# A change to a kernel

A Trainium2 kernel in Tile. Each change is traced through the code before it is run; then its result is given, and at the end why.

## The inputs

From the reference program:

~~~python
D_MODEL = 1024
BATCH = 1
SEQ = 1024
DEPTH = 1
ML_WIDTH = D_MODEL
ML_HEADS = 4
ML_HEAD_DIM = ML_WIDTH // ML_HEADS
ML_CHUNK = 128
CONV_WIDTH = 5
DA_WIDTH = D_MODEL
DA_HEADS = 8
DA_V_DIM = DA_WIDTH // DA_HEADS
DA_QK_DIM = DA_V_DIM // 2
Q_BLOCK = 128
ROPE_THETA = 10000.0
NORM_EPS = 1e-6
SEG_SIZES = (ML_WIDTH,) * 5 + (4 * ML_HEADS,) + (DA_WIDTH,) * 4 + (D_MODEL,) * 2
PROJ_WIDTH = sum(SEG_SIZES)
kernel_name = "hybrid_mlstm_diffattn_gated_block"
_drawn_inputs = setup_inputs
def setup_inputs(seed: int = 0) -> dict:
    key = jax.random.key(seed)
    ks = jax.random.split(key, 14)
    f32 = jnp.float32
    x = jax.random.normal(ks[0], (BATCH, SEQ, D_MODEL), f32)
    positions = (jnp.arange(SEQ, dtype=jnp.int32)[None, :]
                 + jax.random.randint(ks[1], (BATCH, 1), 0, 1024, dtype=jnp.int32))
    norm_g = 1.0 + 0.02 * jax.random.normal(ks[2], (DEPTH, D_MODEL), f32)
    w_in = jax.random.normal(ks[3], (DEPTH, D_MODEL, PROJ_WIDTH), f32) * D_MODEL ** -0.5
    zeros_h = jnp.zeros((ML_HEADS,), f32)
    f_off = jnp.linspace(3.0, 6.0, ML_HEADS, dtype=f32)
    gate_offsets = jnp.stack([zeros_h, f_off, zeros_h, f_off])
    ml_gate_b = 0.1 * jax.random.normal(ks[4], (DEPTH, 4, ML_HEADS), f32) + gate_offsets[None]
    ml_conv_w = jax.random.normal(ks[5], (DEPTH, CONV_WIDTH, 2 * ML_WIDTH), f32) * CONV_WIDTH ** -0.5
    ml_norm_g = 1.0 + 0.02 * jax.random.normal(ks[6], (DEPTH, ML_HEADS, ML_HEAD_DIM), f32)
    da_lambda = 0.1 * jax.random.normal(ks[7], (DEPTH, 4, DA_QK_DIM), f32)
    da_subln_g = 1.0 + 0.02 * jax.random.normal(ks[8], (DEPTH, DA_V_DIM), f32)
    gate_b = 0.02 * jax.random.normal(ks[9], (DEPTH, 2, D_MODEL), f32)
    w_branch_a = jax.random.normal(ks[10], (DEPTH, ML_WIDTH, D_MODEL), f32) * ML_WIDTH ** -0.5
    w_branch_b = jax.random.normal(ks[11], (DEPTH, DA_WIDTH, D_MODEL), f32) * DA_WIDTH ** -0.5
    w_out = jax.random.normal(ks[12], (DEPTH, D_MODEL, D_MODEL), f32) * D_MODEL ** -0.5
    final_g = 1.0 + 0.02 * jax.random.normal(ks[13], (D_MODEL,), f32)
    return {"x": x, "positions": positions, "norm_g": norm_g, "w_in": w_in,
            "ml_gate_b": ml_gate_b, "ml_conv_w": ml_conv_w, "ml_norm_g": ml_norm_g,
            "da_lambda": da_lambda, "da_subln_g": da_subln_g, "gate_b": gate_b,
            "w_branch_a": w_branch_a, "w_branch_b": w_branch_b, "w_out": w_out,
            "final_g": final_g}
def setup_inputs(seed=0):
    import zlib
    import numpy as np
    out = dict(_drawn_inputs(seed))
    spreads = {}
    factors = {'norm_g': 4.497, 'ml_norm_g': 8.0, 'da_subln_g': 8.0, 'gate_b': 8.0, 'final_g': 2.741}
    for name, (base, spread) in spreads.items():
        noise = np.random.default_rng([zlib.crc32(name.encode()), seed]).standard_normal(out[name].shape)
        drawn = base * np.exp(spread * noise) if base else spread * noise
        out[name] = __import__('jax').numpy.asarray(drawn.astype(out[name].dtype))
    for name, factor in factors.items():
        out[name] = (out[name] * factor).astype(out[name].dtype)
    return out
~~~

## The kernel

This version passes the check below. Parts that the changes do not touch are left out, as marked.

~~~python
import numpy as np
import concourse.bass as bass
import concourse.tile as tile
from concourse import mybir
from concourse.masks import make_identity
F32 = mybir.dt.float32
F32R = mybir.dt.float32r
I32 = mybir.dt.int32
AF = mybir.ActivationFunctionType
ALU = mybir.AluOpType
AX = mybir.AxisListType
S = 1024
D = 1024
EPS = 1e-6
NH_A, DH = 4, 256
NH_B = 8
L = 256
NC = S // L
NB = L // 128
LAMBDA_INIT = 0.8 - 0.6 * float(np.exp(-0.0))
OFF = dict(aq=0, ak=1024, av=2048, ao=3072, az=4096, ag=5120, bq=5136, bk=6160, bv=7184, bz=8208, ga=9232, gb=10256)
PI = float(np.pi)
def two_pi_parts():
    full = 2.0 * np.pi
    p1 = np.floor(full * 2.0 ** 9) / 2.0 ** 9
    p2 = np.floor((full - p1) * 2.0 ** 21) / 2.0 ** 21
# ... lines 27 to 33 stand in the diff
           PO=1.7, Wh=0.3, W=2.0, STh=2.1, ST=4.9, th=1.8, t=4.1, aq=9.0, outh=6.6, out=14.0, G=18.9)
class Unit:
    __slots__ = ("cost", "fn", "keys", "tag", "hold", "name", "after", "lane")
    def __init__(self, cost, fn, keys=(), tag=None, hold=0.0, name=None, after=(), lane=0):
        self.cost, self.fn, self.keys = cost, fn, keys
        self.tag, self.hold, self.name, self.after, self.lane = tag, hold, name, after, lane
def wide(t):
    return t.rearrange("p k e -> p (k e)").rearrange("p (k e) -> p k e", e=256)
class Weaver:
    def __init__(self):
        self.now, self.free, self.ends, self.banks, self.out, self.coming = 0.0, {}, {}, {}, [], set()
# ... lines 45 to 61 left out
    def add(self, *units):
        for u in units:
            self.put(u)
    def weave(self, *lists):
        lanes = {}
        for i, un in enumerate(lists):
            total, c = sum(u.cost for u in un) or 1.0, 0.0
            for u in un:
                lanes.setdefault((i, u.lane), []).append((c / total, u))
                c += u.cost
        self.coming = {u.name for un in lists for u in un if u.name}
        heads = list(lanes.values())
        while heads:
            best = min(heads, key=lambda l: (max(self.ready(l[0][1]), self.now), l[0][0]))
            u = best.pop(0)[1]
            self.put(u)
            self.coming.discard(u.name)
            heads = [l for l in heads if l]
class Block:
# ... lines 81 to 86 left out
        self.ml, self.opening = False, True
        for n in ("w1", "w2", "wy", "wr"):
            setattr(self, n, _Late(self, "_" + n))
        self.gc = {}
# ... lines 91 to 94 left out
    def tr(self, out, in_):
        k = in_.shape[0]
        self.t.transpose(out, in_, self.ident[0:k, 0:k])
    def rsqrt(self, pool, ssq, scale, bias, name, bufs=1):
# ... lines 99 to 171 left out
        for seg, i in self.pairs[p]:
# ... lines 173 to 178 left out
        _, p, f = key
# ... lines 180 to 186 left out
        H, Lo = t[:, 0:4], t[:, 4:8]
        lo, hi = slice(0, 4), slice(4, 8)
# ... lines 189 to 216 left out
        T = lambda i: (self.TH[i], self.TL[i])
# ... lines 218 to 306 left out
        last = {}
# ... lines 308 to 310 left out
        nxt = 0
# ... lines 312 to 322 left out
    PIECES = 8
    def proj(self, key, half, done, H=None, name=None):
# ... lines 325 to 328 left out
                box["ps"] = self.psA.tile([128, 512], F32, name="pj", tag="pj", bufs=2)
# ... lines 330 to 338 left out
        un = [Unit(MM * step, lambda i=i: piece(i), (key,)) for i in range(self.PIECES)]
        un[-1].name = name
        return un
    def v_units(self, seg, n, done, after=()):
        box = {}
        def piece(s2, g):
            if g == 0:
                box["ps"] = self.psA.tile([128, 2, 256], F32, name="pj", tag="pj", bufs=2)
            ps = box["ps"]
            i, kh, k0 = g // 4, (g // 2) % 2, 2 * (g % 2)
            wH, wL = (wide(x) for x in self.wt[(seg, n, kh)])
            s = 2 * s2 + i
            c = slice((s % 4) * 128, (s % 4) * 128 + 128)
            for k in range(k0, k0 + 2):
                hH, hL = (x[s // 4][:, 4 * kh + k, c] for x in (self.hH, self.hL))
                for m, (l, r) in enumerate(((hH, wH), (hL, wH), (hH, wL))):
                    self.t.matmul(ps[:, i, :], lhsT=l, rhs=r[:, k, :], start=(kh == 0 and k == 0 and m == 0),
                                  stop=(kh == 1 and k == 3 and m == 2))
            if g == 7:
                done(s2, ps)
        return [Unit(6 * TP, lambda s2=s2, g=g: piece(s2, g), ((seg, n, (g // 2) % 2),), after=after)
                for s2 in range(4) for g in range(8)]
# ... lines 361 to 363 left out
        A, q, cp = self.A, self.a, self.const
# ... lines 365 to 371 left out
        A, q, cp = self.A, self.q, self.const
# ... lines 373 to 383 left out
        ps = self.bank("T")
# ... lines 385 to 388 left out
        v, cp = self.v, self.const
        ps = self.bank("T")
# ... lines 391 to 408 left out
        ssq = pool.tile([128, 1], F32, name="ssqx", bufs=2)
        sq = pool.tile([128, D], F32, name="sq", tag="sq", bufs=2)
        self.a.activation(out=sq, in_=x, func=AF.Square, accum_out=ssq)
        rs = self.rsqrt(pool, ssq, 1.0 / D, EPS, f"rs{i}", bufs=2)
# ... lines 413 to 419 left out
    def first_part(self, pool, j):
        k, i = j % 4, j // 4
        if i == 0:
            self.f[k] = pool.tile([128, D], F32, name="f", tag=f"x{k}").rearrange("p (i s) -> p i s", i=2)
        self.a.mul(self.f[k][:, i], self.xps[j], self.g_in[:, j:j + 1])
    def sums(self, pool, k, half):
        v, p, fb = self.v, self.p, lambda x: x.bitcast(F32)
        f, ps, g = self.f[k], self.xps[k + 4 * half], self.g_in[:, k + 4 * half:k + 4 * half + 1]
# ... lines 428 to 431 left out
        t1, t2 = self.t12[:, 0:512], self.t12[:, 512:1024]
# ... lines 433 to 440 left out
        ps = self.bank("T")
# ... lines 442 to 451 left out
    def lam(self, pool):
        v, a = self.v, self.a
        lp = self.lp
        pr = pool.tile([128, 2, 64], F32, name="pr")
        v.tensor_tensor(out=pr, in0=lp[:, 0::2, :], in1=lp[:, 1::2, :], op=ALU.mult)
        sm = pool.tile([128, 2], F32, name="sm")
        v.tensor_reduce(out=sm, in_=pr, axis=AX.X, op=ALU.add)
        v_e = pool.tile([128, 2], F32, name="v_e")
        a.activation(out=v_e, in_=sm, func=AF.Exp)
        self.nlam = self.const.tile([128, 1], F32, name="nlam")
        v.scalar_tensor_tensor(out=self.nlam, in0=v_e[:, 1:2], scalar=-LAMBDA_INIT, in1=v_e[:, 0:1],
                               op0=ALU.add, op1=ALU.subtract)
    def angles(self, pool):
# ... lines 465 to 467 left out
        ps = self.bank("T")
# ... lines 469 to 471 left out
        t3 = lambda n: pool.tile([128, 8, 32], F32, name=n)
        ang, nh, nl, u = t3("ang"), t3("nh"), t3("nl"), t3("u")
# ... lines 474 to 479 left out
        v.tensor_tensor(out=u, in0=u, in1=nh, op=ALU.subtract)
        v.tensor_scalar(out=nl, in0=u, scalar1=magic, scalar2=None, op0=ALU.add)
        v.tensor_scalar(out=nl, in0=nl, scalar1=-magic, scalar2=None, op0=ALU.add)
        for part in two_pi_parts():
            for n in (nh, nl):
                v.scalar_tensor_tensor(out=ang, in0=n, scalar=-part, in1=ang, op0=ALU.mult, op1=ALU.add)
        lim = float(np.nextafter(np.float32(PI), np.float32(0)))
        v.tensor_scalar(out=ang, in0=ang, scalar1=lim, scalar2=-lim, op0=ALU.min, op1=ALU.max)
# ... lines 488 to 493 stand in the diff
        scol = pool.tile([128, 1], F32, name="scol")
        v.memset(scol, 1.0)
        v.memset(scol[0:64], 0.125)
        self.scol = scol
        self.reps = []
        for i, src in enumerate((cs, sn)):
            rep = pool.tile([128, D], F32, name="rep", tag=f"x{4 + i}").rearrange("p (k a b) -> p k a b", k=8, a=4)
            v.tensor_copy(rep, src.unsqueeze(2).broadcast_to([128, 8, 4, 32]))
            self.reps.append(rep)
    def tables(self, i, g):
        if g == 0:
            t = self.tab.tile([128, S], F32, name=("cosT", "sinT")[i])
            setattr(self, ("cosT", "sinT")[i], t)
        dst = getattr(self, ("cosT", "sinT")[i])
        ps = self.bank("T")
        for k in range(4):
            self.tr(ps[:, k * 128:(k + 1) * 128], self.reps[i][:, 4 * g + k].rearrange("p a b -> p (a b)"))
# ... lines 511 to 521 stand in the diff
            X["used"] += w
            return X["sm"][0:64, X["used"] - w:X["used"]]
        def products(half, part):
            if part == 0:
                X["ps"] = self.psA.tile([128, 512], F32, name="pj", tag="pj", bufs=2)
            if half == 0 and part == 0:
                X["gts"] = self.wpool.tile([128, 8, 128], F32, name="gts", tag="raw").rearrange("p k e -> p (k e)")[0:16]
            ps, w = X["ps"], self.wt[("ag",)][0][:, :, 0:48]
# ... lines 530 to 534 left out
            if part == 1:
                gt = X["gts"][:, half * 512:(half + 1) * 512]
# ... lines 537 to 639 left out
    def gate_units(self, seg, i):
        key = ("w_in", OFF[seg] + 128 * i)
        idx = (0 if seg == "ga" else 8) + i
        def done(half, ps):
            t = self.wpool.tile([128, 512], F32, name="gt", tag="gt")
            self.a.activation(out=t, in_=ps, func=AF.Tanh, scale=0.5, bias=self.gbh[:, idx:idx + 1])
            self.q.dma_start(out=self.tg[seg][i][:, half * 512:(half + 1) * 512], in_=t)
        return sum((self.proj(key, half, lambda ps, half=half: done(half, ps)) for half in range(2)), [])
    def da_proj(self, h, st):
        A, v, a, p, q = self.A, self.v, self.a, self.p, self.q
        w1 = self.w1
# ... lines 651 to 658 left out
        def second(half, pb):
# ... lines 660 to 662 left out
            qH = w1.tile([128, 2, 512], F32R, name="qH", tag="qH", bufs=3)
            qL = w1.tile([128, 2, 512], F32R, name="qL", tag="qL", bufs=3)
            st["q", half] = (qH, qL)
            m = st["m"]
            hl = w1.tile([128, 4, 512], F32R, name="hl", tag="hl", bufs=1)
# ... lines 668 to 686 left out
        qk = []
        for half in range(2):
# ... lines 689 to 691 left out
        for half in range(2):
            z[(half + 1) * self.PIECES - 1].after = ((("G", h - 1, half), LAG["G"]),)
        return qk, z
    def da_v(self, n, sts):
        a, v, w1 = self.a, self.v, self.w1
        def done(s2, ps):
            for i, st in enumerate(sts):
                if s2 == 0:
                    st["v"] = tuple(w1.tile([128, 8, 128], F32R, name=f"v{x}", tag=f"v{x}", bufs=3) for x in "HL")
                vH, vL = (x[:, 2 * s2:2 * s2 + 2, :] for x in st["v"])
                src = ps[:, :, 128 * i:128 * i + 128]
# ... lines 703 to 708 stand in the diff
            if t == 0 and j == 0:
                st["Z"] = w1.tile([128, 2, 8], F32, name="Z", tag="Z", bufs=2)
                st["ms"] = w1.tile([128, 8], F32, name="ms", tag="ms", bufs=2)
                st["att"] = w1.tile([128, S], F32, name="att", tag="att", bufs=1)
            qH, qL = st["q", t // 4]
            c = slice((t % 4) * 128, (t % 4) * 128 + 128)
            Z = st["Z"]
            ps = self.bank("S", (128, S))
            for x, first in ((qH, True), (qL, False)):
# ... lines 718 to 732 left out
        def transposes(t, g):
            pt = st["p", t]
            s = slice((t % 2) * 128, (t % 2) * 128 + 128)
            if t % 2 == 0:
                st["pT", t // 2, g] = (w1.tile([128, 4, 256], F32R, name="pH", tag="pH", bufs=2),
                                       w1.tile([128, 4, 256], F32R, name="pL", tag="pL", bufs=2))
            pH, pL = st["pT", t // 2, g]
            ps = self.bank("T", (128, 4, 128))
            for i in range(4):
                self.tr(ps[:, i, :], pt[:, (4 * g + i) * 128:(4 * g + i + 1) * 128])
            a.copy(pH[:, :, s], ps)
            v.tensor_tensor(out=pL[:, :, s], in0=ps, in1=pH[:, :, s].bitcast(F32), op=ALU.subtract)
        def pv(t2, g):
            vH, vL = st["v"]
            if g == 0:
                st["pv"] = self.bank("PV")
            ps = st["pv"]
            pH, pL = st.pop(("pT", t2, g))
            for i in range(4):
                k = 4 * g + i
                for m, (l, r) in enumerate(((vH, pH), (vH, pL), (vL, pH))):
                    self.t.matmul(ps[:, 0:256], lhsT=l[:, k, :], rhs=r[:, i, :], start=(k == 0 and m == 0), stop=(k == 7 and m == 2))
            if g == 1:
                a.copy(st["att"][:, t2 * 256:(t2 + 1) * 256], ps[:, 0:256])
        def squares(t2):
            pt = self.bank("PV")
# ... lines 759 to 765 left out
            if t2 == 3:
# ... lines 767 to 769 left out
                rs = self.rsqrt(w1, st["ms"], 1.0 / 128.0, zz, "rb")
# ... lines 771 to 775 left out
        def finish():
            rs = st["rs"]
# ... lines 778 to 796 left out
        return dict(
            S=lambda t, j: Unit(4 * MM, lambda: scores(t, j), tag="S", hold=LAG["Sh"], name=("S", h, t, j), after=((("qk", h), LAG["qk"]),)),
            T=lambda t, g: Unit(4 * TP, lambda: transposes(t, g), tag="T", hold=LAG["Th"], name=("T", h, t, g),
                                after=((("S", h, t, 1), LAG["T"]),)),
            PV=lambda t2, g: Unit(12 * TP, lambda: pv(t2, g), tag="PV" if g == 0 else None, hold=LAG["PVh"], name=("PV", h, t2, g),
                                  after=((("T", h, 2 * t2 + 1, g), LAG["PV"]),)),
            M=lambda t2: Unit(2 * TP, lambda: squares(t2), tag="PV", hold=LAG["Mh"], name=("M", h, t2),
                              after=((("PV", h, t2, 1), LAG["M"]), (("z", h if t2 == 3 else -1), 0.0))),
            G=lambda half: Unit(0.0, lambda: scale(half), name=("G", h, half)),
            F=lambda: Unit(TP, finish, tag="PV", hold=LAG["Fh"], after=((("M", h, 3), LAG["F"]),)))
    @staticmethod
    def da_cycle(cur, prev, t):
        before = cur if t > 0 else prev
        un = []
# ... lines 811 to 815 left out
        if prev and t in (4, 5):
            un.append(prev["G"](t - 4))
        own = cur if t >= 3 else prev
        pair = ((t - 1) // 2 - 1) % 4
        if own and t % 2 == 1:
            un += [own["PV"](pair, 0), own["PV"](pair, 1)]
        if before:
            un.append(before["T"]((t - 1) % 8, 0))
        if cur:
            un.append(cur["S"](t, 1))
        if prev and t == 3:
            un.append(prev["F"]())
# ... lines 828 to 861 stand in the diff
        row = lambda c: n * NC + c
        loc = {}
        def prep():
            st["gb"] = []
            for d in range(2):
                t = w2.tile([128, S], F32, name=f"gb{d}", tag=f"gb{d}", bufs=1)
                q.dma_start(out=t, in_=self.gg[d, n * NC:(n + 1) * NC, :].rearrange("(o c) t -> o (c t)", o=1)
                            .broadcast_to([128, S]))
                st["gb"].append(t)
            st["ssq"] = w2.tile([128, 8], F32, name="ssq", tag="ssq", bufs=2)
        def weigh(c, d):
            kH = w2.tile([128, NB, DH], F32R, name="kwH", tag="kwH", bufs=1)
            kL = w2.tile([128, NB, DH], F32R, name="kwL", tag="kwL", bufs=1)
            both = 0 < c < NC - 1
            if both and d == 0:
                pt = loc["kn"][:, c - 1]
            else:
                pt = self.bank("T", (128, NB, DH))
# ... lines 880 to 886 stand in the diff
                a.copy(loc["kn"][:, c - 1], pt)
            for b in range(NB):
                w = gc["ws"][:, row(c), b, d:d + 1]
                a.mul(kH[:, b, :], pt[:, b], w)
                v.scalar_tensor_tensor(out=kL[:, b, :], in0=pt[:, b], scalar=w, in1=kH[:, b, :].bitcast(F32),
                                       op0=ALU.mult, op1=ALU.subtract)
            loc["kw"] = (kH, kL)
        def state(c, d, i):
            vH, vL = st["v"]
            kH, kL = loc["kw"]
# ... lines 897 to 903 stand in the diff
            pairs = []
            for b in range(NB):
                s = c * NB + b
                pairs += [(kH[:, b, k], vH[:, s, :]), (kH[:, b, k], vL[:, s, :]), (kL[:, b, k], vH[:, s, :])]
            self.mm(ps[:, 0:DH + 2], pairs)
            if prev is None:
                v.tensor_copy(C[:, i, :], ps[:, 0:DH + 2])
            else:
                v.scalar_tensor_tensor(out=C[:, i, :], in0=prev[:, i, :], scalar=self.dec[:, d, row(c):row(c) + 1],
                                       in1=ps[:, 0:DH + 2], op0=ALU.mult, op1=ALU.add)
        def split(c):
            for d in range(2):
                if (d, c) in ((0, 0), (1, NC - 1)):
                    continue
                C = loc["C", d, c]
                CH = w2.tile([128, 2, DH + 2], F32R, name=f"CH{d}", tag=f"CH{d}", bufs=1)
                CL = w2.tile([128, 2, DH + 2], F32R, name=f"CL{d}", tag=f"CL{d}", bufs=1)
# ... lines 921 to 941 stand in the diff
                pairs = []
# ... lines 943 to 972 stand in the diff
            al = t2("al")
            v.tensor_tensor(out=al, in0=r, in1=si, op=ALU.mult)
            dw = 1 if b == 0 else 0
            Wc = Ws[dw]
            v.tensor_scalar(out=Wc, in0=Wc, scalar1=r[:, dw:dw + 1], scalar2=None, op0=ALU.mult)
# ... lines 978 to 984 stand in the diff
                v.scalar_tensor_tensor(out=h, in0=inter[:, d, 0:DH], scalar=al[:, d:d + 1], in1=h, op0=ALU.mult, op1=ALU.add)
            loc["W", tt] = Wc
            if b == NB - 1 and c < NC - 1:
                split(c + 1)
        def transposes(tt):
            Wc = loc.pop(("W", tt))
            pt = self.bank("T", (128, 4, 128))
            for i in range(NB):
                self.tr(pt[:, i, :], Wc[:, i * 128:(i + 1) * 128])
            WH = w2.tile([128, NB, 128], F32R, name="WH", tag="WH", bufs=2)
            WL = w2.tile([128, NB, 128], F32R, name="WL", tag="WL", bufs=2)
            a.copy(WH, pt[:, 0:NB])
            v.tensor_tensor(out=WL, in0=pt[:, 0:NB], in1=WH.bitcast(F32), op=ALU.subtract)
            loc["WT", tt] = (WH, WL)
        def pv(tt):
            vH, vL = st["v"]
            WH, WL = loc.pop(("WT", tt))
            s = tt // NB * NB
# ... lines 1003 to 1058 stand in the diff
        h, l = slot("H"), slot("L")
        self.a.copy(h, raw)
        self.v.tensor_tensor(out=l, in0=raw, in1=h.bitcast(F32), op=ALU.subtract)
        return h, l
    def slot(self, which, dt=F32R):
        pool, bufs = {"yb": (self.wy, 16), "mb": (self.wy, 8), "r": (self.wr, 16)}[which]
        return pool.tile([128, S], dt, name="sl_" + which, tag=which, bufs=bufs)
    def mix_units(self, seg, st):
# ... lines 1067 to 1076 left out
        def done(i, half, ps):
            c = slice(half * 512, (half + 1) * 512)
            t, m = st["tg"][:, c], st["m", i][:, c]
            if seg == "gb":
                v.scalar_tensor_tensor(out=m, in0=t, scalar=1.0, in1=ps, op0=ALU.add, op1=ALU.mult)
                return
            v.scalar_tensor_tensor(out=t, in0=t, scalar=1.0, in1=ps, op0=ALU.add, op1=ALU.mult)
            v.tensor_tensor(out=m, in0=m, in1=t, op=ALU.add)
            H, Lo = st["mix", i]
            a.mul(H[:, c], m, 0.5)
            v.scalar_tensor_tensor(out=Lo[:, c], in0=m, scalar=0.5, in1=H[:, c].bitcast(F32), op0=ALU.mult, op1=ALU.subtract)
        w = "w_branch_b" if seg == "gb" else "w_branch_a"
        un = []
# ... lines 1090 to 1096 left out
    def load_wo(self, k, st, which):
        row = self.A["w_out"][0][k * 128:(k + 1) * 128, :]
# ... lines 1099 to 1110 left out
    def out_units(self, st):
# ... lines 1112 to 1119 left out
            st["ssq", t] = self.wy.tile([128, 3], F32, name="ssqo", tag="ssqo", bufs=2)
        cuts = lambda t: (0, 512, 1024) if t < 7 else (0, 512, 768, 1024)
        def piece(t, i, g):
# ... lines 1123 to 1128 left out
                st["ps"] = self.psA.tile([128, 512], F32, name="pj", tag="pj", bufs=2)
# ... lines 1130 to 1136 left out
            x, ssq = st["x", t], st["ssq", t]
            v.tensor_tensor(out=x[:, c], in0=ps, in1=x[:, c], op=ALU.add)
            sq = self.wy.tile([128, D], F32, name="sqo", tag="yraw", bufs=2)
# ... lines 1140 to 1148 left out
            if i == n - 1:
                rs = self.rsqrt(self.wy, ssq[:, i:i + 1], 1.0 / D, st["part"], "ro")
# ... lines 1151 to 1155 left out
        un = [Unit(0.0, begin), Unit(0.0, lambda: load(0))]
# ... lines 1157 to 1160 left out
    def build(self):
# ... lines 1162 to 1171 left out
        def banks(name, **b):
            e = enter(name, "psB", space=bass.MemoryType.PSUM)
            return Unit(0.0, lambda: (setattr(self, "banks", b), e.fn()))
        def leave(*names):
            return Unit(0.0, lambda: [opened.pop(name).__exit__(None, None, None) for name in names])
        do = lambda f, cost=0.0: Unit(cost, f)
        pool = lambda *x, **k: tc.tile_pool(*x, **k)
        with pool(name="const", bufs=1) as self.const, \
                pool(name="dram", bufs=1, space=bass.MemoryType.DRAM) as self.dram, \
                pool(name="psA", bufs=1, space=bass.MemoryType.PSUM) as self.psA, \
                pool(name="wts", bufs=1) as wp, \
                tc.manual_schedule(engines={mybir.EngineType.PE}):
            self.wpool = _Pool(wp, dict(raw=2, wH=3, wL=3, gt=1))
            dt = lambda n: [self.dram.tile([128, S], F32, name=f"{n}{i}") for i in range(8)]
# ... lines 1186 to 1191 stand in the diff
                    self.pairs.append(((seg, 2 * n), (seg, 2 * n + 1)))
                    sinks.append(self.conv_sink(seg, n))
                    self.pairs.append((("ao", 2 * n + i), ("az", 2 * n + i)))
                    sinks.append(self.oz_sink(2 * n + i))
            self.ident = self.const.tile([128, 128], F32, name="ident")
            make_identity(self.nc, self.ident)
            self.mhalf = self.const.tile([128, 8], F32, name="mhalf")
            self.v.memset(self.mhalf, -0.5)
            gq = [("gb", i) for i in range(8)] + [("ga", i) for i in range(8)]
            fill = lambda m: sum((self.gate_units(*gq.pop(0)) for _ in range(m)), [])
            def begin():
# ... lines 1203 to 1206 left out
                keys = [g[0].keys[0] for g in (g0, g1)]
                self.load_x(self.p0, 0)
                self.load_small(self.p0)
                self.load_raw(keys[0])
                self.load_raw(keys[1])
                self.load_rest(self.p0)
                self.load_x(self.p0, 1)
# ... lines 1214 to 1219 stand in the diff
            st3 = {}
            w = Weaver()
            w.add(enter("h", "hpool"), enter("tab", "tab", side="right"), enter("tf", "tf", side="right"),
                  enter("p0", "p0", side="right"), banks("ps0", T=6), do(begin))
            k = self.PIECES
# ... lines 1225 to 1236 stand in the diff
                w.add(*self.pair_units(i, sinks[i]))
            w.add(leave("ps0", "s0", "tf"), enter("w1", "w1", side="right"), banks("ps1", S=2, T=1, PV=1))
            w.banks.update(S=2)
            qk, z = zip(*[self.da_proj(h, sts[h]) for h in range(NH_B)])
            c = len(qk[0]) // 2
            w.add(*qk[0][:c], *z[0], *qk[0][c:], *self.da_v(0, sts[0:2]))
            prev = None
            for h in range(NH_B):
                cur = self.da_parts(h, sts[h])
# ... lines 1246 to 1252 stand in the diff
                    nxt = z[h - 1] + ahead + fill(FILL[h]) + z[h] if h else ahead + fill(FILL[0])
# ... lines 1254 to 1276 stand in the diff
            w.add(do(lambda: setattr(self, "ml", False)), leave("ps2", "w2"), enter("wy", "wy", side="right"))
            yb = lambda x: self.slot("yb")
            loads = [do(lambda k=k: st3.__setitem__(("gb", k), self.load_y(self.yb, k, yb)), 1.0) for k in range(8)]
            w.weave(loads, rest[cut:])
            w.add(leave("h"), enter("wr", "wr"))
            passB = self.mix_units("gb", st3)
            r = lambda x: self.slot("r")
            loads = [do(lambda k=k: st3.__setitem__(("ga", k), self.load_y(self.ya, k, r)), 1.0) for k in range(4)]
            w.add(*passB[:len(passB) // 2])
            w.weave(loads, passB[len(passB) // 2:])
# ... lines 1287 to 1301 left out
        self.pool, self.bufs = pool, bufs
    def tile(self, shape, dt, name=None, tag=None):
        return self.pool.tile(shape, dt, name=name, tag=tag, bufs=self.bufs[tag])
# ... lines 1305 to 1307 left out
    def tile(self, *x, **k):
        return getattr(self.owner, self.attr).tile(*x, **k)
# ... lines 1310 to 1316 left out
    def add(name, a):
        arrays[f"in_{name}_dram"] = a
        args[name] = nc.dram_tensor(f"in_{name}_dram", a.shape, mybir.dt.from_np(a.dtype), kind="ExternalInput").ap()
# ... lines 1320 to 1327 left out
~~~

## The check

Each version is built for the chip and then run in the instruction-level simulator with its race detector on. The run must end, and the outputs must be finite and agree with the reference within bounds. A version can fail by a data race, a semaphore race, a deadlock, NaN or inf, wrong values, a read of memory that it has not written, or a refusal by the build. The simulator fills memory that was never written with NaN and refuses most reads of bytes that still belong to an earlier tile. Tile gives a tile its slot at its first write; tiles of one tag take their slots in the order in which the code first writes them, while other ready work may be reordered; a deadlock over slots is found when the kernel is built.

## Change 1, to the kernel above

~~~diff
--- before.py
+++ after.py
@@ -27,7 +27,7 @@
     p3 = float(np.float32(full - p1 - p2))
     return float(p1), float(p2), p3
 INF = 1.0e9
-FILL = (1, 0, 0, 0, 0, 0, 0, 2, 2, 0, 0, 1, 1, 1, 0)
+FILL = (1, 0, 0, 0, 0, 0, 0, 2)
 MM = 0.214
 TP = 0.109
 LAG = dict(Th=2.2, Sh=3.2, PVh=3.7, Mh=8.1, Fh=5.0, qk=14.0, T=6.8, PV=3.7, M=4.5, F=0.4, TTh=1.9, TT=3.2, POh=1.6,
@@ -488,6 +488,11 @@
         v.tensor_scalar(out=u, in0=ang, scalar1=-1.0, scalar2=None, op0=ALU.mult)
         v.tensor_tensor(out=u, in0=u, in1=ang, op=ALU.max)
         v.tensor_scalar(out=u, in0=u, scalar1=-1.0, scalar2=PI / 2, op0=ALU.mult, op1=ALU.add)
+        self.ang = ang, u
+    def waves(self, pool):
+        v, a = self.v, self.a
+        ang, u = self.ang
+        t3 = lambda n: pool.tile([128, 8, 32], F32, name=n)
         sn, cs = t3("sn"), t3("cs")
         a.activation(out=sn, in_=ang, func=AF.Sin)
         a.activation(out=cs, in_=u, func=AF.Sin)
@@ -511,11 +516,11 @@
         self.v.tensor_scalar(out=dst[:, g * 512:(g + 1) * 512], in0=ps, scalar1=self.scol[:, 0:1], scalar2=None, op0=ALU.mult)
     def ml_gates(self):
         A, v, a, p, q = self.A, self.v, self.a, self.p, self.q
-        cp, pool = self.const, self.w2
+        cp, pool = self.const, self.w1
         X = {}
         def load():
-            X["hm"] = hm = pool.tile([128, 8, DH], F32, name="hm", tag="hm", bufs=1)
-            X["sm"] = sm = pool.tile([128, S], F32, name="gb0", tag="gb0", bufs=1)
+            X["hm"] = hm = pool.tile([128, 8, DH], F32, name="gch", tag="hl", bufs=1)
+            X["sm"] = sm = pool.tile([128, 2, S], F32, name="gsm", tag="kst", bufs=2)[:, 0]
             X["slots"] = [hm[0:64, i, 0:L] for i in range(8)]
             X["used"] = 0
         def small(w):
@@ -703,6 +708,12 @@
                 a.copy(vH, src)
                 v.tensor_tensor(out=vL, in0=src, in1=vH.bitcast(F32), op=ALU.subtract)
         return self.v_units("bv", n, done, ((("PV", 2 * n - 2, 3, 1), 0.0),))
+    def ml_v(self, n):
+        def done(s2, ps):
+            t = self.wpool.tile([128, 512], F32, name="vt", tag="gt").rearrange("p (k e) -> p k e", k=2)
+            self.a.copy(t, ps)
+            self.q.dma_start(out=self.vd[n][:, 2 * s2:2 * s2 + 2, :], in_=t)
+        return self.v_units("av", n, done)
     def da_parts(self, h, st):
         v, a, p, q, w1 = self.v, self.a, self.p, self.q, self.w1
         def scores(t, j):
@@ -828,34 +839,43 @@
         if before:
             un.append(before["T"]((t - 1) % 8, 1))
         return un
-    def ml_proj(self, n, st):
+    def ml_loads(self, n, st):
         v, a, p, q, w2 = self.v, self.a, self.p, self.q, self.w2
-        def qk(seg, i):
-            if i == 0:
-                st[seg] = tuple(w2.tile([128, 2, S], F32R, name=f"{seg}{x}", tag=f"{seg}{x}", bufs=1) for x in "HL")
-            f = w2.tile([128, S], F32, name="kf", tag="kf", bufs=2) if seg == "ak" else \
-                w2.tile([128, S], F32, name="qf", tag="qf", bufs=1)
-            q.dma_start(out=f, in_=self.cd[seg][2 * n + i])
-            st[seg[1] + "f", i] = f
-            H, Lo = st[seg]
-            a.copy(H[:, i, :], f)
-            v.tensor_tensor(out=Lo[:, i, :], in0=f, in1=H[:, i, :].bitcast(F32), op=ALU.subtract)
-        def vv(s2, ps):
-            if s2 == 0:
-                st["v"] = tuple(w2.tile([128, 8, DH + 2], F32R, name=f"v{x}", tag=f"v{x}", bufs=1) for x in "HL")
-                p.memset(st["v"][0][:, :, DH:DH + 2].bitcast(F32), 1.0)
-                p.memset(st["v"][1][:, :, DH:DH + 2].bitcast(F32), 0.0)
-            vH, vL = st["v"]
-            o = lambda x: x[:, 2 * s2:2 * s2 + 2, 0:DH]
-            a.copy(o(vH), ps)
-            v.tensor_tensor(out=o(vL), in0=ps, in1=o(vH).bitcast(F32), op=ALU.subtract)
+        def fetch_k():
+            st["kf"] = [w2.tile([128, S], F32, name="kf", tag="kf", bufs=2) for _ in range(2)]
+            for i in range(2):
+                q.dma_start(out=st["kf"][i], in_=self.cd["ak"][2 * n + i])
+        def fetch_v(half):
+            st["vf"] = w2.tile([128, 4, DH], F32, name="vf", tag="vf", bufs=1)
+            q.dma_start(out=st["vf"], in_=self.vd[n][:, 4 * half:4 * half + 4])
+        def fetch_q():
+            st["qf"] = [w2.tile([128, S], F32, name="qf", tag="gq", bufs=2) for _ in range(2)]
+            for i in range(2):
+                q.dma_start(out=st["qf"][i], in_=self.cd["aq"][2 * n + i])
+        def split_v():
+            st["v"] = vH, vL = tuple(w2.tile([128, 8, DH + 2], F32R, name=f"v{x}", tag=f"v{x}", bufs=1) for x in "HL")
+            p.memset(vH[:, :, DH:DH + 2].bitcast(F32), 1.0)
+            p.memset(vL[:, :, DH:DH + 2].bitcast(F32), 0.0)
+            for s2 in (3, 2, 1, 0):
+                o = lambda x: x[:, 2 * s2:2 * s2 + 2, 0:DH]
+                if s2 == 1:
+                    fetch_v(0)
+                f = st["vf"][:, 2 * (s2 % 2):2 * (s2 % 2) + 2]
+                a.copy(o(vH), f)
+                v.tensor_tensor(out=o(vL), in0=f, in1=o(vH).bitcast(F32), op=ALU.subtract)
+        def split_qk(seg):
+            f = st[seg[1] + "f"]
+            H, Lo = st[seg] = tuple(w2.tile([128, 2, S], F32R, name=f"{seg}{x}", tag=f"{seg}{x}", bufs=1) for x in "HL")
+            for i in range(2):
+                a.copy(H[:, i, :], f[i])
+                v.tensor_tensor(out=Lo[:, i, :], in0=f[i], in1=H[:, i, :].bitcast(F32), op=ALU.subtract)
         def fetch_g():
+            st["g"] = [w2.tile([128, S], F32, name="gA", tag="gq", bufs=2) for _ in range(2)]
             for i in range(2):
-                st["g", i] = w2.tile([128, S], F32, name="gA", tag="gA", bufs=2)
-                q.dma_start(out=st["g", i], in_=self.gd_ml[2 * n + i])
-        un = [Unit(0.0, lambda seg=seg, i=i: qk(seg, i), name=(seg, n)) for seg in ("ak", "aq") for i in range(2)]
-        un += self.v_units("av", n, vv, ((("PO", n - 1, 7), 0.0),))
-        return un, [Unit(0.0, fetch_g)]
+                q.dma_start(out=st["g"][i], in_=self.gd_ml[2 * n + i])
+        do = lambda f, name=None: Unit(0.0, f, name=name)
+        return dict(k=do(fetch_k), vf=do(lambda: fetch_v(1)), q=do(fetch_q), v=do(split_v), sk=do(lambda: split_qk("ak")), sq=do(lambda: split_qk("aq")),
+                    g=do(fetch_g))
     def ml_core(self, n, st):
         v, a, p, q, w2 = self.v, self.a, self.p, self.q, self.w2
         gc = self.gc
@@ -880,7 +900,7 @@
                 for b in range(NB):
                     for i in range(2):
                         s = c * L + b * 128
-                        self.tr(pt[:, b, i * 128:(i + 1) * 128], st["kf", i][:, s:s + 128])
+                        self.tr(pt[:, b, i * 128:(i + 1) * 128], st["kf"][i][:, s:s + 128])
             if both and d == 1:
                 if c == NC - 2:
                     loc["kn"] = w2.tile([128, NC - 2, NB, DH], F32, name="kn", tag="th", bufs=1)
@@ -897,7 +917,8 @@
             to = c + 1 if d == 0 else c - 1
             prev = loc.get(("C", d, c))
             if i == 0:
-                loc["C", d, to] = w2.tile([128, 2, DH + 2], F32, name=f"C{d}", tag=f"C{d}", bufs=2 if d == 0 else 3)
+                loc["C", d, to] = prev if d == 0 and prev is not None else \
+                    w2.tile([128, 2, DH + 2], F32, name=f"C{d}", tag=f"C{d}", bufs=1 if d == 0 else 3)
             C = loc["C", d, to]
             ps = self.bank("T")
             k = slice(i * 128, (i + 1) * 128)
@@ -921,21 +942,42 @@
                 a.copy(CH, C)
                 v.tensor_tensor(out=CL, in0=C, in1=CH.bitcast(F32), op=ALU.subtract)
                 loc["CS", d] = (CH, CL)
-        def t_tile(c, b):
-            tt = c * NB + b
-            if tt == 0:
-                split(0)
-                st["h"] = w2.tile([128, 8, DH], F32, name="hm", tag="hm", bufs=1)
+        def scores(tt):
+            c, b = tt // NB, tt % NB
             ts = slice(tt * 128, tt * 128 + 128)
             qH, qL = st["aq"]
             kH, kL = st["ak"]
-            dirs = [d for d in range(2) if (c > 0 if d == 0 else c < NC - 1)]
             S_ps = self.bank("SS")
             cs = slice(c * L, (c + 1) * L)
             pairs = []
             for i in range(2):
                 pairs += [(qH[:, i, ts], kH[:, i, cs]), (qH[:, i, ts], kL[:, i, cs]), (qL[:, i, ts], kH[:, i, cs])]
             self.mm(S_ps[:, 0:L], pairs)
+            den = w2.tile([128, 2], F32, name="den", tag="den", bufs=3)
+            Ws = []
+            for d in range(2):
+                lo, hi = (0, (b + 1) * 128) if d == 0 else (b * 128, L)
+                W = w2.tile([128, L], F32, name=f"W{d}", tag=f"W{d}", bufs=2)
+                gb, negM = st["gb"][d][:, c * L:(c + 1) * L], gc["negM"][:, row(c), b, d:d + 1]
+                dg, rest = slice(b * 128, (b + 1) * 128), slice((1 - b) * 128, (2 - b) * 128)
+                sg = 1 if d == 0 else -1
+                p.affine_select(out=W[:, dg], in_=gb[:, dg], pattern=[[-sg, 128]], compare_op=ALU.is_ge, fill=-1.0e30, base=0,
+                                channel_multiplier=sg)
+                if hi - lo > 128:
+                    a.activation(out=W[:, rest], in_=gb[:, rest], func=AF.Exp, bias=negM)
+                a.activation(out=W[:, dg], in_=W[:, dg], func=AF.Exp, bias=negM)
+                v.scalar_tensor_tensor(out=W[:, lo:hi], in0=S_ps[:, lo:hi], scalar=1.0 / 64.0, in1=W[:, lo:hi],
+                                       op0=ALU.mult, op1=ALU.mult, accum_out=den[:, d:d + 1])
+                Ws.append(W)
+            loc["S", tt] = (Ws, den)
+        def t_tile(tt):
+            c, b = tt // NB, tt % NB
+            if tt == 0:
+                st["h"] = []
+            st["h"].append(w2.tile([128, DH], F32, name="hm", tag="hm", bufs=9))
+            ts = slice(tt * 128, tt * 128 + 128)
+            qH, qL = st["aq"]
+            dirs = [d for d in range(2) if (c > 0 if d == 0 else c < NC - 1)]
             inter = self.bank("I", (128, 2, 512))
             for d in dirs:
                 CH, CL = loc["CS", d]
@@ -943,30 +985,17 @@
                 for i in range(2):
                     pairs += [(qH[:, i, ts], CH[:, i, :]), (qH[:, i, ts], CL[:, i, :]), (qL[:, i, ts], CH[:, i, :])]
                 self.mm(inter[:, d, 0:DH + 2], pairs)
-            den = w2.tile([128, 2], F32, name="den", tag="den", bufs=2)
-            Ws = []
-            for d in range(2):
-                lo, hi = (0, (b + 1) * 128) if d == 0 else (b * 128, L)
-                W = w2.tile([128, L], F32, name=f"W{d}", tag=f"W{d}", bufs=2)
-                v.tensor_scalar(out=W[:, lo:hi], in0=st["gb"][d][:, c * L + lo:c * L + hi],
-                                scalar1=gc["negM"][:, row(c), b, d:d + 1], scalar2=0.0, op0=ALU.add, op1=ALU.min)
-                a.activation(out=W[:, lo:hi], in_=W[:, lo:hi], func=AF.Exp)
-                dg = W[:, b * 128:(b + 1) * 128]
-                sg = 1 if d == 0 else -1
-                p.affine_select(out=dg, in_=dg, pattern=[[-sg, 128]], compare_op=ALU.is_ge, fill=0.0, base=0,
-                                channel_multiplier=sg)
-                v.scalar_tensor_tensor(out=W[:, lo:hi], in0=S_ps[:, lo:hi], scalar=1.0 / 64.0, in1=W[:, lo:hi],
-                                       op0=ALU.mult, op1=ALU.mult, accum_out=den[:, d:d + 1])
-                Ws.append(W)
+            ds = slice(dirs[0], dirs[-1] + 1)
+            isb = w2.tile([128, 2, DH + 2], F32, name="isb", tag="isb", bufs=2)
+            a.copy(isb[:, ds], inter[:, ds, 0:DH + 2])
+            inter = isb
+            Ws, den = loc.pop(("S", tt))
             si = gc["sint"][:, row(c), b, :]
             t2 = lambda nm: w2.tile([128, 2], F32, name=nm, tag=nm, bufs=2)
-            ds = slice(dirs[0], dirs[-1] + 1)
             qn = t2("qn")
             v.tensor_tensor(out=qn[:, ds], in0=inter[:, ds, DH], in1=si[:, ds], op=ALU.mult)
             v.tensor_tensor(out=den[:, ds], in0=den[:, ds], in1=qn[:, ds], op=ALU.add)
-            ab = t2("ab")
-            v.tensor_scalar(out=ab, in0=den, scalar1=-1.0, scalar2=None, op0=ALU.mult)
-            v.tensor_tensor(out=den, in0=den, in1=ab, op=ALU.max)
+            v.scalar_tensor_tensor(out=den, in0=den, scalar=-1.0, in1=den, op0=ALU.mult, op1=ALU.max)
             v.tensor_tensor(out=den, in0=den, in1=gc["emt"][:, row(c), b, :], op=ALU.max)
             r = t2("rr")
             v.reciprocal(out=r, in_=den)
@@ -978,7 +1007,7 @@
             dg = slice(b * 128, (b + 1) * 128)
             v.scalar_tensor_tensor(out=Wc[:, dg], in0=Ws[1 - dw][:, dg], scalar=r[:, 1 - dw:2 - dw], in1=Wc[:, dg],
                                    op0=ALU.mult, op1=ALU.add)
-            h = st["h"][:, tt, :]
+            h = st["h"][tt]
             d0 = dirs[0]
             a.mul(h, inter[:, d0, 0:DH], al[:, d0:d0 + 1])
             for d in dirs[1:]:
@@ -1003,56 +1032,65 @@
             pairs = [(x[:, i, :], y[:, s + i, 0:DH]) for x, y in ((WH, vH), (WH, vL), (WL, vH)) for i in range(NB)]
             o = self.bank("PO")[:, 0:DH]
             self.mm(o, pairs)
-            h = st["h"][:, tt, :]
+            h = st["h"][tt]
             v.tensor_tensor(out=h, in0=o, in1=h, op=ALU.add)
-            sq = w2.tile([128, DH], F32, name="sqh", tag="sqh", bufs=1)
-            a.activation(out=sq, in_=h, func=AF.Square, accum_out=st["ssq"][:, tt:tt + 1])
+            a.activation(out=o, in_=h, func=AF.Square, accum_out=st["ssq"][:, tt:tt + 1])
             if tt == 7:
                 rs = self.rsqrt(w2, st["ssq"], 1.0 / DH, EPS, "rh")
                 for t in range(8):
-                    a.mul(st["h"][:, t, :], st["h"][:, t, :], rs[:, t:t + 1])
+                    a.mul(st["h"][t], st["h"][t], rs[:, t:t + 1])
         def out(i, half):
             ps = self.bank("T")
             for k in range(4):
-                self.tr(ps[:, k * 128:(k + 1) * 128], st["h"][:, 4 * half + k, i * 128:(i + 1) * 128])
-            g = st["g", i]
+                self.tr(ps[:, k * 128:(k + 1) * 128], st["h"][4 * half + k][:, i * 128:(i + 1) * 128])
+            g = st["g"][i]
             c = slice(half * 512, (half + 1) * 512)
             v.scalar_tensor_tensor(out=g[:, c], in0=ps, scalar=self.mlg[:, 2 * n + i:2 * n + i + 1], in1=g[:, c],
                                    op0=ALU.mult, op1=ALU.mult)
             if half == 1:
                 q.dma_start(out=self.ya[2 * n + i], in_=g)
-        TT = lambda t: Unit(2 * TP, lambda: transposes(t), tag="T", hold=LAG["TTh"], name=("TT", n, t), lane="P",
-                            after=((("t", n, t), LAG["TT"]),))
-        PO = lambda t: Unit(6 * TP, lambda: pv(t), tag="PO", hold=LAG["POh"], name=("PO", n, t), lane="P",
-                            after=((("TT", n, t), LAG["PO"]),))
-        def W_(c, d):
-            kept = d == 0 and 0 < c < NC - 1
-            return Unit(0.0 if kept else 4 * TP, lambda: weigh(c, d), tag=None if kept else "T", hold=LAG["Wh"],
-                        name=("W", n, c, d), lane="W",
-                        after=((("ak", n), LAG["W"]), (("t", n, c * NB - 1 if d == 0 else -1), 0.0)))
-        ST = lambda c, d, i: Unit(6 * TP, lambda: state(c, d, i), tag="T", hold=LAG["STh"], lane="W",
-                                  name=("ST", n, c, d) if i else None, after=((("W", n, c, d), LAG["ST"]),))
-        un = [Unit(0.0, prep)]
-        for c in range(NC - 1, 0, -1):
-            un += [W_(c, 1), ST(c, 1, 0), ST(c, 1, 1)]
-        for tt in range(8):
-            c, b = tt // NB, tt % NB
-            un.append(Unit(18 * TP, lambda c=c, b=b: t_tile(c, b), tag="I", hold=LAG["th"], name=("t", n, tt), lane="t",
-                           after=((("aq", n), LAG["aq"]), (("ST", n, c - 1, 0), LAG["t"]), (("ST", n, c + 1, 1), LAG["t"]),
-                                  (("TT", n, tt - 2), 0.0), (("ST", n, c if b == NB - 1 else -1, 0), 0.0))))
-            fwd = b == 0 and c < NC - 1
-            if tt:
-                un.append(TT(tt - 1))
-            if fwd:
-                un.append(W_(c, 0))
-            if tt:
-                un.append(PO(tt - 1))
-            if fwd:
-                un += [ST(c, 0, 0), ST(c, 0, 1)]
-        tail = [TT(7), PO(7)]
-        late = [Unit(4 * TP, lambda i=i, half=half: out(i, half), tag="T", hold=LAG["outh"], after=((("PO", n, 7), LAG["out"]),))
-                for i in range(2) for half in range(2)]
-        return un, tail, late
+        do = lambda f: Unit(0.0, f)
+        states = lambda c, d: [do(lambda: weigh(c, d))] + [do(lambda i=i: state(c, d, i)) for i in range(2)]
+        return dict(prep=do(prep), states=states, split=do(lambda: split(0)),
+                    S=lambda t: do(lambda: scores(t)), I=lambda t: do(lambda: t_tile(t)),
+                    T=lambda t: do(lambda: transposes(t)), P=lambda t: do(lambda: pv(t)),
+                    out=lambda half: [do(lambda i=i: out(i, half)) for i in range(2)])
+    def ml_units(self, cores, ld, other):
+        un = []
+        for n, x in enumerate(cores):
+            nxt, last = (cores[n + 1], ld[n + 1]) if n + 1 < len(cores) else (None, None)
+            back = cores[n - 1]["out"] if n else None
+            st = [x["states"](c, 1) for c in range(NC - 1, 0, -1)]
+            if n == 0:
+                un += [x["prep"], ld[0]["sk"], ld[0]["v"], ld[0]["sq"], *other(12), *st[0], *other(2)]
+            else:
+                un += st[0][1:] + other(1)
+            un += st[1] + other(1) + [x["S"](0)] + st[2] + other(1) + [x["split"]]
+            for t in range(8):
+                c, b = t // NB, t % NB
+                if t:
+                    un.append(x["T"](t - 1))
+                un.append(x["I"](t))
+                if t == 1 and n:
+                    un += [ld[n - 1]["g"], *back(0), *back(1)]
+                if t == 2 and nxt:
+                    un += [last["k"], last["q"]]
+                if t:
+                    un.append(x["P"](t - 1))
+                if b == 0 and c < NC - 1:
+                    un += x["states"](c, 0)
+                if t < 7:
+                    un.append(x["S"](t + 1))
+                un += other((5, 5, 5, 5, 6, 6, 0, 0)[t])
+                if t == 6 and nxt:
+                    un += [nxt["prep"], last["vf"], last["sk"]]
+            if nxt:
+                un.append(last["sq"])
+                un += nxt["states"](NC - 1, 1)[:1]
+            un += other(2) + [x["T"](7)] + other(2) + [x["P"](7)]
+            if nxt:
+                un += [last["v"]] + other(1)
+        return un
     def load_y(self, src, i, slot):
         raw = self.wy.tile([128, S], F32, name="yraw", tag="yraw", bufs=2)
         self.q.dma_start(out=raw, in_=src[i])
@@ -1186,6 +1224,7 @@
             self.tg = {"ga": dt("tga"), "gb": dt("tgb")}
             self.ya, self.yb, self.gd_ml = dt("ya"), dt("yb"), dt("gm")
             self.cd = {"aq": dt("cq"), "ak": dt("ck")}
+            self.vd = [self.dram.tile([128, 8, DH], F32, name=f"vd{i}") for i in range(NH_A)]
             self.pairs, sinks, self.praws, self.f = [], [], {}, {}
             for n in range(NH_A):
                 for i, seg in enumerate(("ak", "aq")):
@@ -1214,6 +1253,7 @@
                 self.norm_gain()
                 for i in range(4):
                     self.norm_x(self.p0, i)
+                self.angles(self.p0)
                 self.load_w(keys[0])
             sts = [dict() for _ in range(NH_B)]
             stm = [dict() for _ in range(NH_A)]
@@ -1225,12 +1265,11 @@
             g0, g1, g2, g3 = (fill(1) for _ in range(4))
             w.add(*[do(lambda i=i: self.transpose_block(i), 8 * TP) for i in range(4)])
             w.add(do(lambda: [self.split_h(0, k, self.xps[k]) for k in range(8)]))
-            w.add(do(lambda: [self.first_part(self.p0, j) for j in (0, 1)]))
+            w.add(do(lambda: [self.first_part(self.p0, j) for j in range(8)]))
             w.add(do(lambda: ([self.norm_x(self.p0, i) for i in range(4, 8)], self.params())))
-            w.add(do(lambda: [self.first_part(self.p0, j) for j in (2, 3, 4, 5, 6, 7)]))
             tx = [do(lambda k=k: self.transpose_x(k), 4 * TP) for k in (0, 4, 1, 5, 2, 6, 3, 7)]
             w.add(*g0[:k], *g1[:k], *tx)
-            w.add(*g0[k:], *g1[k:], do(lambda: (self.angles(self.p0), self.lam(self.p0))), *g2)
+            w.add(*g2[:k], *g0[k:], *g1[k:], do(lambda: (self.waves(self.p0), self.lam(self.p0))), *g2[k:])
             w.add(*[do(lambda i=i, g=g: self.tables(i, g), 4 * TP) for i in range(2) for g in range(2)])
             w.add(do(lambda: setattr(self, "opening", False)), leave("p0"), enter("s0", "s0", side="right"), *g3)
             for i in range(len(self.pairs)):
@@ -1246,7 +1285,8 @@
                 main = sum((self.da_cycle(cur, prev, t) for t in range(8)), [])
                 ahead = qk[h + 1] if h + 1 < NH_B else []
                 if h + 1 == NH_B:
-                    nxt = fill(FILL[h]) + z[h]
+                    gl, gmm, late = self.ml_gates()
+                    nxt = gl + fill(1) + gmm + z[h] + fill(FILL[h] - 1)
                 elif h % 2 == 1:
                     nxt = ahead + self.da_v((h + 1) // 2, sts[h + 1:h + 3]) + fill(FILL[h])
                 else:
@@ -1254,23 +1294,18 @@
                 w.weave(main, nxt)
                 prev = cur
             end = sum((self.da_cycle(None, prev, t) for t in range(6)), [])
-            w.weave(end[:-3], fill(FILL[8]))
+            w.weave(end[:-3], self.ml_v(0), late)
             more, c = fill(1), self.PIECES // 2
             w.add(*more[:c], end[-3], *more[c:2 * c], end[-2], *more[2 * c:3 * c], end[-1], *more[3 * c:])
             w.add(leave("ps1", "w1", "tab"))
-            w.add(do(lambda: setattr(self, "ml", True)))
             w.add(enter("w2", "w2", side="right"), banks("ps2", T=2, SS=1, PO=1, I=1))
-            w.banks.update(T=2)
-            gl, gmm, late = self.ml_gates()
-            w.add(*gl, *fill(FILL[9]), *gmm)
-            for n in range(NH_A):
-                pr, oz = self.ml_proj(n, stm[n])
-                core, tail, out = self.ml_core(n, stm[n])
-                if n == 0:
-                    pr = pr + fill(FILL[10])
-                w.weave(late, pr)
-                w.weave(oz + core, fill(FILL[11 + n]))
-                late = tail + out
+            ld = [self.ml_loads(n, stm[n]) for n in range(NH_A)]
+            cores = [self.ml_core(n, stm[n]) for n in range(NH_A)]
+            g, c = fill(1), self.PIECES
+            stream = fill(1) + self.ml_v(1) + g[:c] + self.ml_v(2) + g[c:] + self.ml_v(3) + fill(2)
+            other = lambda n: [stream.pop(0) for _ in range(min(n, len(stream)))]
+            w.add(ld[0]["k"], ld[0]["vf"], ld[0]["q"], *self.ml_units(cores, ld, other), *stream)
+            late = [ld[-1]["g"], *cores[-1]["out"](0), *cores[-1]["out"](1)]
             rest = fill(len(gq))
             cut = len(rest) // 4
             w.weave(late, rest[:cut])
~~~

### Trace

**1. The hunks in order.**
- `FILL` is cut to 8 entries.
- `angles` is split into `angles` and `waves`, in pool `p0`.
- `ml_gates` takes `w1`, with tags `hl` and `kst` instead of `hm` and `gb0`.
- `ml_v` is new: PSUM `pj`, `gt` in SBUF, DRAM `vd`.
- `ml_loads` replaces `ml_proj`, with tags `kf`, `vf`, `gq`, `vH/vL`, `ak*` and `aq*`.
- `weigh` indexes `st["kf"][i]`. `state` updates the forward C in place, with `C0` at bufs 1.
- `scores` is separated from `t_tile`; the mask comes before the exponential; `isb` is new; `hm` becomes 9 tiles.
- `pv` squares into PSUM, and `ml_units` fixes the order.
- `vd` is declared.
- `first_part` moves before `norm_x(4..7)`, and `g2[:k]` moves earlier.
- The gates are woven into head 7, and the tail of `build` changes.

**2. Opening.** Does `waves` miss a local of `angles`? It reads `v, a, ang, u, t3, pool`. It defines all of them, and `self.ang = ang, u` is set in `begin`, which runs earlier. `magic` and `nh/nl` stay in `angles`. The `T` bank that `angles` takes in `begin` precedes the `xps` transposes and is read by work that does not need them. `first_part` for j = 0..7 reads `xps[j]` after the four `transpose_block` units. `f[k]` takes tag `x{k}` for k = 0..3, while `norm_x(4..7)` follows. The x readers of tiles 0..3 are already emitted, so this closes. `g2[:k]` before `g0[k:]` leaves three weights open, and `wH=3, wL=3` holds three.

**3. Fill counts.** The start takes 4 of 16. Head 0 takes 1. Head 7 takes `fill(1)` and `fill(FILL[h] - 1)`, which is 2 more. `more` takes 1, and `g`, `fill(1)` and `fill(2)` take 4. That makes 12, and `rest` gets 4, so none is lost. All eight "gb" tiles are among the first, before `passB`.

**4. Gates in w1.** `gch` is [128,8,256] F32, 8192 bytes, and `hl` is [128,4,512], 8192 bytes. The last `hl` writer is `qk[7]`, woven during head 6, so the slot is free in time. `gsm` is 8192 bytes on `kst`. Head 6's scores end before head 7's main list, which only scores `cur`. The allocation of `kst` and the body of the gates are left out. `leave("ps1", "w1", "tab")` comes after the weave that contains `late`.

**5. Is vd read before it is written?** A proj half has 8 units, so a fill has 16, and a `v_units` has 32. The stream is fill 0–15, v1 16–47, g half 48–55, v2 56–87, g half 88–95, v3 96–127, fills 128–159.
- Head 0 takes 12+2+1+1 = 16, then 5+5+5+5+6+6 = 32, so 48 are emitted when `last["vf"]` comes at t = 6. v1 ended at 47.
- The end of head 0 takes 2+2+1, giving 53. Head 1 takes 3, giving 56, then 32, giving 88. v2 ended at 87.
- Then 5+3 = 8 gives 96, plus 32 gives 128. v3 ended at 127.

Each fetch follows its four stores, with not one unit to spare. v0 is finished in the weave before `ld[0]["vf"]`. The fetch then waits for a DMA that Tile orders through the DRAM tile.

**6. Weights across a split fill.** During v2, g's weight and the two halves of v2 are live, three tiles in three slots. v3's first weight needs one of these slots, and the readers of all three are ahead of v3 in PE order, so no cycle forms. The prefetch lines are left out.

**7. split_v.** s2 = 3 reads `vf[:,2:4]` (blocks 6, 7) and s2 = 2 reads `vf[:,0:2]` (4, 5). At s2 = 1 `fetch_v(0)` takes the one `vf` slot after both readers, then 2:4 gives blocks 2, 3, and s2 = 0 gives 0, 1. The indices are right. `last["v"]` comes after `P(7)`, the last reader of the old `vH/vL`.

**8. Single-buffered tiles at the head change.** `prep` and `sk` for the next head come at t = 6, after `S(7)`, the last reader of `gb` and `ak`. `sq` comes after `I(7)`, the last reader of `aq`. New `kf` comes at t = 2; the last fresh transpose is `weigh(0,0)` at t = 0, and c = 1, 2 use `kn`. Tag `gq` goes qf(n), g(n-1), qf(n+1), and each pair is consumed before the next is needed. The early `weigh(3,1)` sets `kw` in its own `loc`, and the next head skips it with `st[0][1:]`.

**9. In-place C0.** `states(c,0)` runs between I(2c) and I(2c+1). `split(c)` has already copied C into CH/CL, and I(2c+1) reads only those. `split(c+1)` follows the update. For c = 0 `prev` is None, and a new tile is made. The update reads and writes identical elements of one slice. Closed by `a.copy(CH, C)`.

**10. Does hm deadlock with 9 slots?** At t = 1 of head n≥1, the previous 8 tiles are unread by `out`, I(0) holds the ninth, and I(1) wants a tenth before `back(0)` in program order. I(1)'s matmuls and its `isb` copy do not touch `hm`; only `a.mul(h, ...)` waits. The PE then reaches `out`'s transposes, which need T banks released by T(0)'s ACT and DVE readers and by `out`'s own DVE multiply. Those are ready work and may pass the waiting multiply. The old tiles are then freed. There is no cycle, since nothing in `back` depends on I(1)'s h.

**11. Scores.** For d = 0, b = 1, `rest` is 0:128 and lo:hi is 0:256. For d = 1, b = 0, `rest` is 128:256. For the short cases only `dg` is written, and lo:hi equals it. Does the lost `min` with 0 give inf? Masked entries become -1e30 before Exp and give 0; allowed entries were the ones bounded by the running maximum whose negative is `negM`, whose computation is left out. W has 2 slots: t and t+1 are live at S(t+1), and T(t) precedes S(t+2). `den` with 3 is enough. GpSimd touches only SBUF.

**12. PSUM.** `isb[:, ds]` copies only the written directions. Afterwards `inter[:, ds, DH]` reads exactly those. The square into `o` is a 4-byte ScalarE write to PSUM, legal by the Trainium skill's PSUM page, after DVE has read `o`; Tile orders the two engines on the bank. ps2 has T 2, SS 1, PO 1 and I 2, and with pj 2 in `psA` that is 8 banks. `ml_v` units are the only pj users inside `ml_units` besides fills, one after another.

**13. Space in w2.** The change is vf +4096, qf and gA merged -4096, hm +1024, C0 -2064, isb +4128, sqh -1024, about +2 KiB. The total cannot be formed.

**14. Weighing.** No fault is shown. The closest accesses are the `vd` fetch at t = 6, closed by the count `(5, 5, 5, 5, 6, 6, 0, 0)`, and the tenth `hm` tile, closed by `back` depending on nothing from I(1). What remains rests on the unprinted gate body under ps1 and on space. The forecast is a pass.

Verdict before the run: it passes the check (chance of passing: 77 in 100).

### Result

The version passed the check. It also gave the right result on a Trainium2 chip.

## Why change 1 passed

A near version produced NaN or inf:

~~~text
NonfiniteError: vd1_125 has 65536 nan elements, 50%
~~~

From that version to this one:

~~~diff
--- before.py
+++ after.py
@@ -1082,5 +1082,5 @@
                 if t < 7:
                     un.append(x["S"](t + 1))
-                un += other(5 if t < 6 else 1)
+                un += other((5, 5, 5, 5, 6, 6, 0, 0)[t])
                 if t == 6 and nxt:
                     un += [nxt["prep"], last["vf"], last["sk"]]
~~~

The risk is emission order between `ml_v`'s stores to `vd[n]` and the fetch `last["vf"]` at `t == 6`. Each `ml_v` is 4 x 8 = 32 units, and its last unit issues the store of blocks 6 and 7. The stream places v1 at units 16 to 47, v2 at 56 to 87 and v3 at 96 to 127, so the fetches need 48, 88 and 128 units emitted.

This version emits 12+2+1+1 = 16 before the `t` loop. `other((5, 5, 5, 5, 6, 6, 0, 0)[t])` then adds 32 by `t == 6`, which gives exactly 48. Five at the head's end, three in the next head's opening and 32 more give 88, then 128.

The near line, `other(5 if t < 6 else 1)`, gives 30 + 1 = 31, so 47, 87 and 127, one short each time. `fetch_v(1)` of head 1 then reads `vd[1][:, 4:8]` before its last store is emitted. In straight code like this, of the writes to a tile Tile by itself makes a read wait only for those that come before it in the code. Blocks 6 and 7 are 128 x 2 x 256 = 65536 elements, half of the fetched 131072, which matches "vd1_125 has 65536 nan elements, 50%". The rule that unwritten memory reads as NaN comes from the check. Heads 2 and 3 would also be one short; not run.

The trace in hindsight. Step 5 decided it: it counted 48, 88 and 128 emitted units against stores ending at 47, 87 and 127, and said there was "not one unit to spare". The near version's message confirms that, because one unit fewer gives the 65536 NaN elements.

Steps 3, 7, 12 and 13 recount correctly: 12 fills used and 4 left, the block indices, 8 banks, and 2064 bytes of growth over the tiles that step 13 lists (it leaves out the third `den` buffer and the dropped `ab`, a few bytes each).

Steps 2, 4, 6 and 11 rested partly on left-out lines: the opening's bodies, the gate body and `kst` users, the weight prefetch, and how `negM` is computed. The pass settles those for this version and input, as it does the tenth `hm` tile of step 10 and the space of step 13. The separate chip run gave the right result.

To carry over. When a change hand-interleaves a producer's units with a consumer's fetch through a DRAM tile, add up the units emitted before each fetch, for every head, and compare with the index of the unit that issues the last store it reads.
